# Hybrid transformer layer: recurrent branch, sparse attention, gated feed-forward

A Trainium2 kernel in Tile, and a series of changes to it. Each change is traced through the code, then its result is given.

The kernel keeps activations transposed, with features on the partitions and 288 token columns (256 prompt tokens and 8 sequences of 4). `load_w` streams weights through `raw` tiles, `split` cuts each into a high and a low part on the scalar and the vector or GpSimd engine, and `mm3` sums three products in PSUM. `run` drives generators of matmul units and, at each numbered yield, calls the functions that `at` registered for that step, in the order of registration; the recurrence, block compression and attention run this way between the units. In the attention phase `soft0`, `soft1` and `soft2` compute a softmax in place in a `pr` tile (four slots) over vector, scalar and vector engine, and tensor-engine transposes read it afterwards. Tile derives the waits from the tile accesses, under `tc.manual_schedule()`.

## The inputs

The reference program's inputs, by name, type and shape:

~~~text
x_prompt: float32 [1, 256, 2048]
x_sample: float32 [8, 4, 2048]
cache_kv_cmp: float32 [1, 20, 128, 2, 2, 128]
cache_kv_slc: float32 [1, 20, 128, 2, 2, 128]
cache_kv_win: float32 [1, 8, 256, 2, 2, 128]
state_rnn_h: float32 [1, 8, 1024]
state_rnn_conv: float32 [1, 8, 3, 1024]
state_ffn_conv: float32 [1, 8, 2, 6144]
page_table: int32 [8, 2]
norm_mix: float32 [1, 2048]
w_in: float32 [1, 2048, 8728]
rnn_conv_w: float32 [1, 4, 1024]
rnn_conv_b: float32 [1, 1024]
rnn_wa: float32 [1, 8, 128, 128]
rnn_ba: float32 [1, 1024]
rnn_wx: float32 [1, 8, 128, 128]
rnn_bx: float32 [1, 1024]
rnn_lambda: float32 [1, 1024]
cmp_w: float32 [1, 2, 32, 128, 128]
cmp_pos: float32 [1, 2, 32, 128]
w_proj_rnn: float32 [1, 1024, 2048]
w_proj_att: float32 [1, 1024, 2048]
w_out: float32 [1, 2048, 2048]
norm_ffn: float32 [1, 2048]
ffn_w_gate: float32 [1, 2048, 6144]
ffn_w_up: float32 [1, 2048, 6144]
ffn_conv_w: float32 [1, 3, 6144]
ffn_conv_b: float32 [1, 6144]
ffn_w_down: float32 [1, 6144, 2048]
norm_final: float32 [2048]
~~~

## The kernel

This version passes the check below. Parts that the changes do not touch are left out, as marked.

~~~python
import math
from contextlib import ExitStack
import numpy as np
import concourse.bass as bass
import concourse.tile as tile
from concourse import mybir
from concourse._compat import with_exitstack
F32 = mybir.dt.float32
F32R = mybir.dt.float32r
BF16 = mybir.dt.bfloat16
I32 = mybir.dt.int32
AF = mybir.ActivationFunctionType
ALU = mybir.AluOpType
AX = mybir.AxisListType
PSUM = bass.MemoryType.PSUM
P = 128
D = 2048
NP = 256
NB = 8
TS = 4
NS = NB * TS
N = NP + NS
KD = D // P
DR = 1024
RB = DR // P
NH = 8
NG = 2
HPG = NH // NG
DFF = 6144
FB = DFF // P
NPOOL = 20
EPS = 1e-6
BIG = 1e30
SC = 1.0 / math.sqrt(P)
RW = 3 + NP + NB * (3 + TS)
RC = RW - 3
FW = 2 + NP + NB * (2 + TS)
FC = FW - 2
SLOPE = [2.0 ** -(h + 1) for h in range(NH)]
V_GM, V_GF, V_GL = 0, 16, 32
V_CW, V_CB, V_BA, V_BX, V_LAM = 48, 80, 88, 96, 104
V_FW, V_FB = 112, 256
V_N = 304
C_ID, C_NDP, C_NDC, C_CM, C_SL = 0, 128, 512, 544, 576
C_NDS, C_NDSC, C_SLR, C_REP, C_MP, C_RM = 584, 872, 1000, 1002, 1130, 1134
C_N = 1142
# ... lines 47 to 75 left out
def body(ctx, tc, a, o):
    nc = tc.nc
    V, S, G, T = nc.vector, nc.scalar, nc.gpsimd, nc.tensor
    ctx.enter_context(tc.manual_schedule())
    cst = ctx.enter_context(tc.tile_pool(name="cst", bufs=1))
    wt = ctx.enter_context(tc.tile_pool(name="wt", bufs=3))
    hp = ctx.enter_context(tc.tile_pool(name="hp", bufs=1))
    tmp = ctx.enter_context(tc.tile_pool(name="tmp", bufs=2))
    ps = ctx.enter_context(tc.tile_pool(name="ps", bufs=2, space=PSUM))
    def bank(tag, bufs):
        return lambda: ps.tile([P, 512], F32, tag=tag, name="ps_" + tag, bufs=bufs)
    psg, pss, pst, pso, psb = bank("g", 2), bank("s", 2), bank("t", 1), bank("o", 1), bank("b", 2)
    def pool(name, side="left", bufs=1):
        cm = tc.tile_pool(name=name, bufs=bufs, side=side, reuse_waits="tile")
        return cm, cm.__enter__()
    def close(cm):
        cm.__exit__(None, None, None)
    def w_tiles(src, shape=(8, P)):
        raw = wt.tile([P, *shape], F32, tag="raw", name="raw", bufs=4)
        if src is not None:
            nc.sync.dma_start(raw, src)
        return raw
    def w_parts(raw):
        shape = list(raw.shape)
        wh = wt.tile(shape, F32R, tag="wh", name="wh", bufs=3)
        wl = wt.tile(shape, F32R, tag="wl", name="wl", bufs=3)
        return wh, wl
    srcs = [a[w][j, i] for w, n in (("wxr", RB), ("wgr", RB), ("wq", NH), ("wks", 4), ("wkw", 4))
            for j in range(n) for i in range(2)]
    srcs += [a["wcm"][0, lh, k] for lh in range(2) for k in range(2)] + [a["wgn"]]
    GN = len(srcs) - 1
# ... lines 107 to 119 left out
    def load_w():
        i = at_[0]
        at_[0] += 1
        while len(ready) < min(i + 3, len(srcs)):
            while len(raws) < min(len(ready) + 4, len(srcs)):
                src = srcs[len(raws)]
                raws.append(w_tiles(src, src.shape[1:]))
            n = len(ready)
            if n == GN:
                w = wt.tile([P, KD, 64], F32R, tag="wh", name="wg2", bufs=3)
                V.memset(w[:, :, 24:32].bitcast(F32), 0.0)
                ready.append((w[:, :, 0:24], w[:, :, 32:56], w))
            else:
                ready.append(w_parts(raws[n]))
            split(*ready[n][:2], raws[n], G if n in on_pool else V)
        return ready[i]
    def split(hi, lo, src, eng=V):
        S.activation(hi, src, AF.Copy)
        eng.tensor_sub(lo, src, hi.bitcast(F32))
    def split3(part, src):
        rest = ap.tile([P, 512], F32, tag="rest", name="rest", bufs=2)
        shape = part(0).shape
        r = rest[:, :int(np.prod(shape[1:]))]
        if len(shape) == 3:
            r = r.rearrange("p (a b) -> p a b", b=shape[2])
        elif len(shape) == 4:
            r = r.rearrange("p (a b c) -> p a b c", b=shape[2], c=shape[3])
        S.activation(part(0), src, AF.Copy)
        yield r
        S.activation(part(1), r, AF.Copy)
        V.tensor_sub(part(2), r, part(1))
    def mm3(out, wh, wl, xh, xl, first, last):
        T.matmul(out, wh, xh, start=first, stop=False)
        T.matmul(out, wh, xl, start=False, stop=False)
        T.matmul(out, wl, xh, start=False, stop=last)
    def unit(out, n, xh, xl):
        for i in range(n):
            wh, wl = load_w()
            for k in range(8):
                kk = 8 * i + k
                mm3(out, wh[:, k], wl[:, k], xh[:, kk], xl[:, kk], kk == 0, kk == 8 * n - 1)
            if i < n - 1:
                yield
    late = []
    def run(gens, side=None):
        n = 0
        for g in gens:
            old, late[:] = late[:], []
            for _ in g:
                for f in old:
                    f()
                old, late[:] = late[:], []
                for f in (side or {}).get(n, ()):
                    f()
                n += 1
            late[:] = old + late
    vec = cst.tile([P, V_N], F32, name="vec")
    nc.sync.dma_start(vec[:, V_GM:V_GM + KD], a["vec"][:, V_GM:V_GM + KD])
    cs = cst.tile([P, C_N], F32, name="cs")
    ones = cst.tile([P, P], F32, name="ones")
    V.memset(ones, 1.0)
    mhalf = cst.tile([P, 4], F32, name="mhalf")
    V.memset(mhalf, -0.5)
    warm = tmp.tile([P, 4], F32, tag="rt", name="warm", bufs=1)
    S.activation(warm, mhalf, AF.Copy)
    ident = cs[:, C_ID:C_ID + P]
    def vcol(c, j):
        return vec[:, c + j:c + j + 1]
    hh = hp.tile([P, KD, N], F32R, tag="hh", name="hh")
    hl = hp.tile([P, KD, N], F32R, tag="hl", name="hl")
    def norm_in(x, gcol, hi, lo):
        S.activation(hi, x, AF.Copy, scale=gcol)
        V.scalar_tensor_tensor(lo, x, gcol, hi.bitcast(F32), op0=ALU.mult, op1=ALU.subtract)
    def squares(acc, x, first):
        if first:
            G.tensor_mul(acc[:, :N], x, x)
        else:
            sq = tmp.tile([P, N], F32, tag="sx", name="sq", bufs=3)
            G.tensor_mul(sq, x, x)
            G.tensor_add(acc[:, :N], acc[:, :N], sq)
    def new_acc():
        acc = tmp.tile([P, 384], F32, tag="acc", name="acc", bufs=1)
        V.memset(acc[:, N:], 0.0)
        return acc
    def rms_sum(q, acc, first, last):
        for tb in range(3):
            T.matmul(q[:, tb:tb + 1], acc[:, tb * P:(tb + 1) * P], ones[:, 0:1], start=first and tb == 0, stop=last,
                     skip_group_check=True)
    def rms_diag(q):
        ms = tmp.tile([P, 4], F32, tag="ms", name="ms", bufs=1)
        V.tensor_scalar(ms[:, :3], q[:, :3], 1.0 / D, EPS, op0=ALU.mult, op1=ALU.add)
        rt = tmp.tile([P, 4], F32, tag="rt", name="rt", bufs=1)
        G.tensor_tensor(rt[:, :3], ms[:, :3], mhalf[:, :3], op=ALU.pow)
        dg = tmp.tile([P, 384], F32, tag="dg", name="dg", bufs=1)
        V.tensor_scalar_mul(dg[:, 0:P], ident, rt[:, 0:1])
        S.activation(dg[:, P:2 * P], ident, AF.Copy, scale=rt[:, 1:2])
        V.tensor_scalar_mul(dg[:, 2 * P:], ident, rt[:, 2:3])
        return dg
    def rms_bcast(dg):
        q = pss()
        T.matmul(q[:, :N], ones, dg[:, :N], start=True, stop=True)
        return q
    def rms_rows(q):
        rb = tmp.tile([P, N], F32, tag="rb", name="rb", bufs=1)
        S.activation(rb, q[:, :N], AF.Copy)
        return rb
    xcm, xp = pool("xp", side="right")
    acc = new_acc()
    kz = [psb(), psb(), pst(), pso()]
    for c in range(8):
        xc = xp.tile([P, 2, N], F32, tag="xc", name="xc", bufs=8)
        raw = w_tiles(None)
        wh, wl = w_parts(raw)
        for ks in ((0, 1), (1, 2)) if c == 0 else ((0, 2),):
            nc.sync.dma_start(xc[:, ks[0]:ks[1]], a["x"][:, 2 * c + ks[0]:2 * c + ks[1]])
            nc.sync.dma_start(raw[:, 4 * ks[0]:4 * ks[1]], a["wkc"][c][:, 4 * ks[0]:4 * ks[1]])
        for k2 in range(2):
            k = 2 * c + k2
            norm_in(xc[:, k2], vcol(V_GM, k), hh[:, k], hl[:, k])
            squares(acc, xc[:, k2], k == 0)
            split(wh[:, 4 * k2:4 * k2 + 4], wl[:, 4 * k2:4 * k2 + 4], raw[:, 4 * k2:4 * k2 + 4])
            for j in range(4):
                mm3(kz[j][:, :N], wh[:, 4 * k2 + j], wl[:, 4 * k2 + j], hh[:, k], hl[:, k], k == 0, k == KD - 1)
    nc.sync.dma_start(cs, a["cst"])
    nc.sync.dma_start(vec[:, KD:], a["vec"][:, KD:])
    close(xcm)
    zcm, zp = pool("zp")
    q_sb = zp.tile([P, NH, N], F32, name="q_sb")
    ycm, yp = pool("yp")
    kcm, kp = pool("kp", side="right")
    kv = [(yp if i else kp).tile([P, 4, N], F32, name=f"kv{i}") for i in range(3)]
    gt = yp.tile([56, N], F32, name="gt")
    kc = [yp.tile([P, NG, 9, 16], F32, name=f"kc{c}") for c in range(2)]
    yh = yp.tile([P, RB, N], F32R, name="yh")
    yl = yp.tile([P, RB, N], F32R, name="yl")
    rcm, rp = pool("rp", side="right")
    xr = rp.tile([P, RB, RW], F32, name="xr")
    gr = rp.tile([P, RB, N], F32, name="gr")
    st = rp.tile([P, RB, NB, 3], F32, name="st")
    h0 = rp.tile([P, RB, NB], F32, name="h0")
    A = rp.tile([P, RB, RW], F32, name="A")
    B = rp.tile([P, RB, RW], F32, name="B")
    C = rp.tile([P, RB, RW], F32, name="C")
    orn = rp.tile([P, RB, 36], F32, name="orn")
    nc.gpsimd.dma_start(st, a["rcs"])
    nc.gpsimd.dma_start(h0, a["rh0"])
    rb = None
    def samp(t):
        return t[:, :, 3 + NP:].rearrange("p k (b t) -> p k b t", t=3 + TS)
    def ptok(t):
        return t.rearrange("p (b t) -> p b t", t=TS)
# ... lines 271 to 274 left out
    def xr_out(j, q):
        V.tensor_mul(xr[:, j, 3:3 + NP], q[:, :NP], rb[:, :NP])
        V.tensor_mul(xs[:, j, :, 3:], ptok(q[:, NP:N]), ptok(rb[:, NP:]))
# ... lines 278 to 294 left out
    pt_i = cst.tile([1, 2 * NB], I32, name="pt_i")
    nc.sync.dma_start(pt_i, a["pt"])
    pages = []
    def page(i):
        return bass.ds(pages[i], 1)
    lam = vec[:, V_LAM:V_LAM + 8]
    lt = [rp.tile([P, 8], F32, name=f"lt{i}") for i in range(6)]
    sp4 = rp.tile([P, 8], F32, name="sp4")
    def r_lam0():
        V.tensor_scalar(lt[0], lam, -1.0, None, op0=ALU.mult)
        V.tensor_tensor(lt[1], lam, lt[0], op=ALU.min)
        S.activation(lt[2], lt[1], AF.Exp)
    def r_lam1():
        V.tensor_scalar(lt[3], lt[2], 2.0, None, op0=ALU.add)
        V.reciprocal(lt[3], lt[3])
        V.tensor_mul(lt[3], lt[3], lt[2])
        G.tensor_mul(lt[4], lt[3], lt[3])
        G.memset(lt[5], 1.0 / 19.0)
        for n in (17, 15, 13, 11, 9, 7, 5, 3, 1):
            G.tensor_mul(lt[5], lt[5], lt[4])
            G.tensor_scalar(lt[5], lt[5], 1.0 / n, None, op0=ALU.add)
    def r_lam2():
        G.tensor_mul(lt[5], lt[5], lt[3])
        G.tensor_scalar(lt[5], lt[5], 8.0, None, op0=ALU.mult)
        V.tensor_scalar(lt[0], lt[0], 0.0, 4.0, op0=ALU.max, op1=ALU.mult)
        G.tensor_add(sp4, lt[5], lt[0])
    def unit_xr(j):
        q = psg()
        yield from unit(q[:, :N], 2, hh, hl)
        xr_out(j, q)
        yield
    def unit_gr(j):
        q = psg()
        yield from unit(q[:, :N], 2, hh, hl)
        V.tensor_mul(gr[:, j], q[:, :N], rb)
        yield
    def unit_q(j):
        q = psg()
        yield from unit(q[:, :N], 2, hh, hl)
        V.scalar_tensor_tensor(q_sb[:, j], q[:, :N], SC / SLOPE[j], rb, op0=ALU.mult, op1=ALU.mult)
        yield
    def unit_kv(br, j):
        q = psg()
        yield from unit(q[:, :N], 2, hh, hl)
        V.tensor_mul(kv[br][:, j], q[:, :N], rb)
        if j == 3:
            nc.gpsimd.dma_start(o[f"kv{br}"], kv[br])
        yield
    cvs = {}
    def r_conv0(j):
        cv = tmp.tile([P, RC], F32, tag="cv", name="cv")
        S.activation(cv, xr[:, j, 3:3 + RC], AF.Identity, scale=vcol(V_CW + 24, j), bias=vcol(V_CB, j))
        wab = rp.tile([P, 2, P], F32, tag="wab", name="wab", bufs=2)
        nc.gpsimd.dma_start(wab, a["wab"][j])
        cvs[j] = cv, wab
    def r_conv1(j):
        cv = cvs[j][0]
        for w in range(3):
            V.scalar_tensor_tensor(cv, xr[:, j, w:w + RC], vcol(V_CW + 8 * w, j), cv, op0=ALU.mult, op1=ALU.add)
    def r_gate0(j):
        cv, wab = cvs[j]
        pr, pi = pss(), pss()
        T.matmul(pr[:, :RC], wab[:, 0], cv, start=True, stop=True)
        T.matmul(pi[:, :RC], wab[:, 1], cv, start=True, stop=True)
        cvs[j] = cv, pr, pi
    def r_gate1(j):
        cv, pr, pi = cvs[j]
        S.activation(A[:, j, :RC], pr[:, :RC], AF.Sigmoid, bias=vcol(V_BA, j))
        S.activation(C[:, j, :RC], pi[:, :RC], AF.Sigmoid, bias=vcol(V_BX, j))
        S.activation(A[:, j, :RC], A[:, j, :RC], AF.Tanh, scale=sp4[:, j:j + 1])
        G.tensor_mul(C[:, j, :RC], C[:, j, :RC], cv)
        G.tensor_scalar(B[:, j, :RC], A[:, j, :RC], 1.0, None, op0=ALU.add)
    def r_gate2(j):
        V.reciprocal(B[:, j, :RC], B[:, j, :RC])
    def r_sqrt():
        S.activation(A[:, :, :RC], A[:, :, :RC], AF.Sqrt)
    def r_gelu():
        S.activation(gr, gr, AF.Gelu_apprx_tanh)
    def r_scan0(j):
        V.scalar_tensor_tensor(A[:, j, :RC], A[:, j, :RC], 2.0, B[:, j, :RC], op0=ALU.mult, op1=ALU.mult)
        G.tensor_mul(A[:, j, :RC], A[:, j, :RC], C[:, j, :RC])
        G.tensor_scalar(B[:, j, :RC], B[:, j, :RC], 2.0, -1.0, op0=ALU.mult, op1=ALU.add)
    def r_scan1(j):
        V.tensor_tensor_scan(C[:, j, :NP], B[:, j, :NP], A[:, j, :NP], 0.0, op0=ALU.mult, op1=ALU.add)
    def r_samples():
        for t in range(TS):
            pv = h0 if t == 0 else samp(C)[:, :, :, t - 1]
            V.tensor_mul(samp(C)[:, :, :, t], samp(B)[:, :, :, t], pv)
            V.tensor_add(samp(C)[:, :, :, t], samp(C)[:, :, :, t], samp(A)[:, :, :, t])
        G.tensor_copy(orn[:, :, 0:1], C[:, :, NP - 1:NP])
        G.tensor_copy(orn[:, :, 1:9], samp(C)[:, :, :, TS - 1])
        G.tensor_copy(orn[:, :, 9:12], xr[:, :, NP:NP + 3])
        for j in range(RB):
            G.tensor_copy(orn[:, j, 12:36].rearrange("p (b t) -> p b t", t=3), xs[:, j, :, TS:TS + 3])
        nc.gpsimd.dma_start(o["rnn"], orn)
    def r_out0(j):
        y = gr[:, j]
        V.tensor_mul(y[:, :NP], C[:, j, :NP], y[:, :NP])
        V.tensor_mul(ptok(y[:, NP:]), samp(C)[:, j, :, 0:TS], ptok(y[:, NP:]))
    def r_out1(j):
        split(yh[:, j], yl[:, j], gr[:, j])
    side = {}
    def at(n, f, *args):
        side.setdefault(n, []).append(lambda: f(*args))
# ... lines 399 to 410 left out
    at(34, r_samples)
    run([unit_xr(j) for j in range(2, RB)] + [unit_gr(j) for j in range(RB)] + [unit_q(j) for j in range(NH)], side)
    close(rcm)
    ccm, cp = pool("cp", side="right")
    zero = cp.tile([P, 2], F32R, name="zero")
    V.memset(zero.bitcast(F32), 0.0)
    pos = cp.tile([P, 2, 32], F32, name="pos")
    nc.gpsimd.dma_start(pos, a["pos"])
    def cmp_load(c, b):
        if not pages:
            pages.extend(nc.sync.value_load(pt_i[0:1, i:i + 1], min_val=0, max_val=NPOOL - 1) for i in range(2 * NB))
        sg = cp.tile([P, 2, 16, 16], F32, tag="sg", name="sg", bufs=8)
        for pg in range(2):
            nc.sync.dma_start(sg[:, pg], a["cmp"][page(2 * b + pg), c].rearrange("o p l n -> (o p) l n"))
        sgs[c, b] = sg
    sgs, chs = {}, {}
    def cmp_rows(t, b):
        return t[:, :, 2:290].rearrange("p l (a x s) -> p a l x s", a=2, s=9)[:, :, :, :, b]
    def cmp_prompt(t, g):
        return t[:, :, 2:290].rearrange("p l (n g s) -> p l n g s", g=2, s=9)[:, :, :, g, 8]
    def cmp_tiles(c, lh):
        ch = cp.tile([P, 8, 292], F32R, tag="ch", name="ch", bufs=2)
        cl = cp.tile([P, 8, 292], F32R, tag="cl", name="cl", bufs=2)
        l0 = 8 * lh
        for g in range(NG):
            split(cmp_prompt(ch, g), cmp_prompt(cl, g),
                  kv[0][:, c * 2 + g, :NP].rearrange("p (n l) -> p l n", l=16)[:, l0:l0 + 8, :])
        for k in range(2):
            for g in range(2):
                split(ch[:, :, 290 * k + g], cl[:, :, 290 * k + g], pos[:, c, 16 * k + l0:16 * k + l0 + 8])
        chs[c, lh] = ch, cl
    def cmp_split(c, lh, b):
        (ch, cl), sg = chs[c, lh], sgs[c, b]
        split(cmp_rows(ch, b), cmp_rows(cl, b), sg[:, :, 8 * lh:8 * lh + 8, :])
    def unit_cmp(c):
        pc = psb()
        for lh in range(2):
            for k in range(2):
                wh, wl = load_w()
                ch, cl = chs[c, lh]
                if lh == 0 and k == 0:
                    T.matmul(pc[:, 272:274], wh[:, 0], zero, start=True, stop=False, skip_group_check=True)
                for l in range(8):
                    f = lambda t: t[:, l, 20 * k:20 * k + 272]
                    for n, (w, x) in enumerate(((wh, ch), (wh, cl), (wl, ch))):
                        T.matmul(pc[:, 2 * k:2 * k + 272], w[:, l], f(x), start=lh == 0 and k == 0 and l == 0 and n == 0,
                                 stop=lh == 1 and k == 1 and l == 7 and n == 2, skip_group_check=True)
                if lh == 1 and k == 1:
                    cmp_out(c, pc)
                yield
    def cmp_out(c, pc):
        pb = tmp.tile([P, 2], F32, tag="pb", name="pb")
        V.tensor_copy(pb, pc[:, 0:2])
        V.tensor_add(pb, pc[:, 272:274], pb)
        for g in range(NG):
            V.tensor_scalar(kc[c][:, g, :, 0:15], pc[:, 2:272].rearrange("p (n g s) -> p s n g", s=9, g=2)[:, :, :, g],
                            pb[:, 0:1], None, op0=ALU.add)
    def unit_gn():
        w = load_w()[2]
        q = psg()
        for k in range(KD):
            T.matmul(q[:56, :N], w[:, k, 0:56], hh[:, k], start=k == 0, stop=False)
            T.matmul(q[:56, :N], w[:, k, 0:56], hl[:, k], start=False, stop=k == KD - 1)
        V.tensor_mul(gt, q[:56, :N], rb[:56])
        yield
    V.memset(kc[0], 0.0)
    V.memset(kc[1], 0.0)
    side = {}
    at(0, cmp_tiles, 0, 0)
    at(1, cmp_tiles, 0, 1)
    for b in range(NB):
# ... lines 482 to 493 left out
    mA = mp.tile([P, KD, N], F32, name="mA")
    acm, ap = pool("ap")
    def unit_gate(w, j):
        q = psg()
        yield from unit(q[:, :N], 2, hh, hl)
        th = tmp.tile([P, N], F32, tag="th", name="th")
        V.tensor_mul(th, q[:, :N], rb)
        S.activation(th, th, AF.Tanh, scale=0.5)
        return th
    def part_a(j):
        th = yield from unit_gate(a["wga"], j)
        yield
        q = psg()
        yield from unit(q[:, :N], 1, yh, yl)
        V.scalar_tensor_tensor(mA[:, j], th, 1.0, q[:, :N], op0=ALU.add, op1=ALU.mult)
        yield
    gts = ap.tile([P, 3, 24], F32, name="gts")
    gs = ap.tile([P, 6], F32, name="gs")
    def p_gates():
        gq = pst()
        V.memset(gts, 0.0)
        for tb in range(3):
            n = min(P, N - tb * P)
            T.transpose(gq[:n, tb * 64:tb * 64 + 56], gt[:, tb * P:tb * P + n], ident[:56, :56])
        for tb in range(3):
            n = min(P, N - tb * P)
            S.activation(gts[:n, tb], gq[:n, tb * 64:tb * 64 + 24], AF.Copy)
            V.tensor_add(gts[:n, tb], gq[:n, tb * 64 + 32:tb * 64 + 56], gts[:n, tb])
        S.activation(gts, gts, AF.Tanh, scale=0.5)
        V.tensor_scalar(gts, gts, 0.5, 0.5, op0=ALU.mult, op1=ALU.add)
    def p_rows():
        gq = pst()
        T.matmul(gq[:, :24], cs[:NS, C_REP:C_REP + P], gts[:NS, 2], start=True, stop=True)
        so = ap.tile([P, NB, 16], F32, tag="so", name="so")
        gsr = so.rearrange("p a b -> p (a b)")[:, :24].rearrange("p (x h) -> p x h", h=HPG)
        V.tensor_mul(gsr, gq[:, :24].rearrange("p (x h) -> p x h", h=HPG),
                     cs[:, C_MP:C_MP + HPG].unsqueeze(1).to_broadcast([P, 6, HPG]))
        V.tensor_reduce(gs, gsr, axis=AX.X, op=ALU.add)
    qs = ap.tile([P, NG, NB, 16], F32, name="qs")
    qr = ap.tile([P, NG, NB, 3, 16], BF16, name="qr")
    def p_queries():
        for g in range(NG):
            V.tensor_copy(qs[:, g].rearrange("p b (h t) -> p b h t", t=TS),
                          q_sb[:, g * HPG:(g + 1) * HPG, NP:].rearrange("p h (b t) -> p b h t", t=TS))
    def p_queries3():
        for g in range(NG):
            for r in split3(lambda x: qr[:, g, :, x], qs[:, g]):
                V.tensor_sub(r, qs[:, g], qr[:, g, :, 0])
    vn = ap.tile([P, 2, NG, 2, P], F32, name="vn")
    vs = ap.tile([NS, 2, NG, P], F32, name="vs")
    def p_values(br, g):
        q = psb()
        for tb in range(2):
            T.transpose(q[:, tb * P:(tb + 1) * P], kv[br][:, 2 + g, tb * P:(tb + 1) * P], ident)
        T.transpose(q[:NS, 256:384], kv[br][:, 2 + g, NP:], ident)
        S.activation(vn[:, br - 1, g], q[:, :256].rearrange("p (b e) -> p b e", b=2), AF.Copy)
        S.activation(vs[:, br - 1, g], q[:NS, 256:384], AF.Copy)
    vcs = ap.tile([P, NG, P], F32, name="vcs")
    vcp = ap.tile([P, NH, P], F32, name="vcp")
    def p_cmp_copy():
        vr = pct[:, :P].rearrange("p (h n) -> p h n", n=16)
        for h in range(NH):
            G.tensor_copy(vr[:, h], kc[1][:, h // HPG, 8])
    def p_cmp_values():
        vr = pct[:, :P].rearrange("p (h n) -> p h n", n=16)
        q = pss()
        for g in range(NG):
            T.transpose(q[:, P + g * P:2 * P + g * P], kc[1][:, g, 0:8].rearrange("p b n -> p (b n)"), ident)
        T.transpose(q[:, 0:P], vr.rearrange("p h n -> p (h n)"), ident)
        rest = ap.tile([P, 512], F32, tag="rest", name="vc", bufs=2)
        S.activation(rest[:, :P], q[:, :P], AF.Copy)
        G.tensor_mul(vcp, rest[:, :P].unsqueeze(1).to_broadcast([P, NH, P]),
                     cs[:, C_RM:C_RM + NH].unsqueeze(2).to_broadcast([P, NH, P]))
        S.activation(vcs, q[:, P:3 * P].rearrange("p (g e) -> p g e", g=2), AF.Copy)
    pcs = ap.tile([P, 2, NH, 16], F32, name="pcs")
    t16 = ap.tile([P, 2, NH], F32, name="t16")
    pct = ap.tile([P, NP], F32, name="pct")
    def p_cmp_soft():
        q = pss()
        for h in range(NH):
            for tb in range(2):
                T.matmul(q[:, tb * 128 + h * 16:tb * 128 + h * 16 + 16], q_sb[:, h, tb * P:(tb + 1) * P],
                         kc[0][:, h // HPG, 8], start=True, stop=True)
        for tb in range(2):
            V.tensor_add(pcs[:, tb], q[:, tb * 128:tb * 128 + 128].rearrange("p (h n) -> p h n", n=16),
                         cs[:, C_NDC + 16 * tb:C_NDC + 16 * tb + 16].unsqueeze(1).to_broadcast([P, NH, 16]))
        V.tensor_reduce(t16, pcs, axis=AX.X, op=ALU.max)
        for tb in range(2):
            G.tensor_sub(pcs[:, tb], pcs[:, tb], t16[:, tb].unsqueeze(2).to_broadcast([P, NH, 16]))
            G.tensor_mul(pcs[:, tb], pcs[:, tb], cs[:, C_SL:C_SL + 8].unsqueeze(2).to_broadcast([P, NH, 16]))
    def p_cmp_exp():
        S.activation(pcs, pcs, AF.Exp)
    def p_cmp_mask():
        def rows(tb):
            return cs[:, C_CM + 16 * tb:C_CM + 16 * tb + 16].unsqueeze(1).to_broadcast([P, NH, 16])
        for tb in range(2):
            G.tensor_mul(pcs[:, tb], pcs[:, tb], rows(tb))
    def p_cmp_norm():
        V.tensor_reduce(t16, pcs, axis=AX.X, op=ALU.add)
        V.tensor_scalar(t16, t16, 1e-30, None, op0=ALU.max)
        V.reciprocal(t16, t16)
        V.tensor_mul(t16, t16, gts[:, 0:2, 0:8])
        for tb in range(2):
            G.tensor_mul(pcs[:, tb], pcs[:, tb], t16[:, tb].unsqueeze(2).to_broadcast([P, NH, 16]))
    def p_cmp_turn():
        q = pss()
        for tb in range(2):
            T.transpose(q[:, tb * P:(tb + 1) * P], pcs[:, tb].rearrange("p h n -> p (h n)"), ident)
        S.activation(pct, q[:, :NP], AF.Copy)
    def soft0(key, sp, segs, nd, scale, gates):
        pr = ap.tile([P, 384], F32, tag="pr", name="pr", bufs=4)
        mx = ap.tile([P, 2], F32, tag="mx", name="mx", bufs=4)
        sm = ap.tile([P, 2], F32, tag="sm", name="sm", bufs=4)
        for i, (s0, s1) in enumerate(segs):
            V.tensor_tensor_reduce(pr[:, s0:s1], sp[:, s0:s1], nd[:, s0:s1], 1.0, -3e38, op0=ALU.add, op1=ALU.max,
                                   accum_out=mx[:, i:i + 1])
        V.tensor_scalar(mx[:, :len(segs)], mx[:, :len(segs)], scale, -1.0, op0=ALU.mult, op1=ALU.mult)
        sx[key] = pr, mx, sm, segs, scale, gates
    def soft1(key):
        pr, mx, sm, segs, scale, gates = sx[key]
        for i, (s0, s1) in enumerate(segs):
            S.activation(pr[:, s0:s1], pr[:, s0:s1], AF.Exp, scale=scale, bias=mx[:, i:i + 1], accum_out=sm[:, i:i + 1])
    def soft2(key):
        pr, mx, sm, segs, scale, gates = sx[key]
        n = len(segs)
        V.tensor_scalar(sm[:, :n], sm[:, :n], 1e-30, None, op0=ALU.max)
        V.reciprocal(sm[:, :n], sm[:, :n])
        for i, (s0, s1) in enumerate(segs):
            V.tensor_scalar(pr[:, s0:s1], pr[:, s0:s1], sm[:, i:i + 1], gates[:, i:i + 1], op0=ALU.mult, op1=ALU.mult)
    sx, pts, heads, pTs = {}, {}, {}, {}
    def h_score(h, br):
        g = h // HPG
        sp = pss()
        kT = kv[br][:, g]
        T.matmul(sp[:, 0:128], q_sb[:, h, 0:P], kT[:, 0:P], start=True, stop=True)
        T.matmul(sp[:, 128:384], q_sb[:, h, P:NP], kT[:, 0:NP], start=True, stop=True)
        soft0((h, br), sp, ((0, 128), (128, 384)), cs[:, C_NDP:C_NDP + 384], SLOPE[h], gts[:, 0:2, br * 8 + h])
    def h_turn(h, br):
        q = pst()
        for i in range(3):
            T.transpose(q[:, i * P:(i + 1) * P], sx[h, br][0][:, i * P:(i + 1) * P], ident)
        pTs[h, br] = ap.tile([P, 384], F32, tag="pT", name="pT", bufs=2)
        S.activation(pTs[h, br], q[:, :384], AF.Copy)
    def h_value(h, br):
        g = h // HPG
        if br == 1:
            heads[h] = pso()
        ot, pT = heads[h], pTs[h, br]
        T.matmul(ot[:, :NP], vn[:, br - 1, g, 0], pT[:, 0:NP], start=br == 1, stop=False)
        T.matmul(ot[:, P:NP], vn[:, br - 1, g, 1], pT[:, NP:384], start=False, stop=False)
        if br == 2:
            T.matmul(ot[:, :NP], vcp[:, h], pct, start=False, stop=True)
            S.activation(q_sb[:, h, :NP], ot[:, :NP], AF.Copy)
    def kslc(t, b):
        for pg in range(2):
            nc.sync.dma_start(t[:, pg], a["slk"][page(2 * b + pg)].rearrange("o p g t -> (o p) g t"))
    def vslc(t, b):
        for pg in range(2):
            nc.sync.dma_start(t[:, pg], a["slv"][page(2 * b + pg)].rearrange("o p g t -> (o p) g t"))
    def kwin(t, b):
        nc.sync.dma_start(t, a["wik"][b])
    def vwin(t, b):
        nc.sync.dma_start(t, a["wiv"][b])
    def s_load(kind, load, b):
        sx["raw", kind, b] = ap.tile([P, 2, NG, P], F32, tag="kt", name="kt", bufs=3)
        load(sx["raw", kind, b], b)
    def s_parts0(kind, b):
        raw = sx["raw", kind, b]
        k3 = ap.tile([P, 3, 2, NG, P], BF16, tag="k3", name="k3", bufs=3)
        g = split3(lambda x: k3[:, x], raw)
        G.tensor_sub(next(g), raw, k3[:, 0])
        sx[kind, b] = k3, g
    def s_parts1(kind, b):
        k3, g = sx[kind, b]
        for _ in g:
            pass
    def s_key(br, b):
        if b == 3:
            sx["ss"] = ap.tile([P, NG, 2, NB, 16], F32, tag="ss", name="ss")
# ... lines 673 to 685 left out
    def s_soft(br, g):
        ss = sx["ss"][:, g].rearrange("p a b r -> p (a b r)")
        sp = pss()
        for pg in range(2):
            T.transpose(sp[:, pg * P:(pg + 1) * P], ss[:, pg * P:(pg + 1) * P], ident)
        T.matmul(sp[:, 256:288], qs[:, g].rearrange("p b r -> p (b r)"), kv[br][:, g, NP:], start=True, stop=True)
        soft0(("p", br, g), sp, ((0, 288),), cs[:, C_NDS:C_NDS + 288], cs[:, C_SLR + g:C_SLR + g + 1],
              gs[:, br * 2 + g:br * 2 + g + 1])
    def s_turn(br, g):
# ... lines 695 to 699 left out
        pT = ap.tile([P, 2, NB, 3, 16], BF16, tag=f"pTs{br}{g}", name="pTs")
        pN = ap.tile([NS, NB, 16], F32, tag=f"pNs{br}{g}", name="pNs")
# ... lines 702 to 707 left out
    def s_turn1(br, g):
        for _ in pts[br, g][2]:
            pass
    def s_cmp_soft(g):
        sp = pss()
        T.matmul(sp[:, :P], qs[:, g].rearrange("p b r -> p (b r)"), kc[0][:, g, 0:8].rearrange("p b n -> p (b n)"),
                 start=True, stop=True)
        soft0(("c", g), sp, ((0, 128),), cs[:, C_NDSC:C_NDSC + P], cs[:, C_SLR + g:C_SLR + g + 1], gs[:, g:g + 1])
    pcT = ap.tile([P, NG, NB, 16], F32, name="pcT")
    def s_cmp_turn():
        qt = pss()
        for g in range(NG):
            T.transpose(qt[:, g * P:(g + 1) * P], sx["c", g][0][:, :P], ident)
        V.tensor_copy(pcT, qt[:, :256].rearrange("p (g b r) -> p g b r", g=2, r=16))
    def s_first():
        sx["o"] = [psb()[:, :384].rearrange("p (b x r) -> p b x r", b=NB, x=3) for _ in range(NG)]
        for g in range(NG):
            ot = sx["o"][g]
            T.matmul(ot[:, :, 0], vcs[:, g], pcT[:, g], start=True, stop=False, skip_group_check=True)
            for br in (1, 2):
                T.matmul(ot[:, :, 0], vs[:, br - 1, g], pts[br, g][1], start=False, stop=False, skip_group_check=True)
    def s_value(br, b):
        v3 = sx[f"v{br}", b][0]
        for g in range(NG):
            for pg in range(2):
                for x in range(3):
                    T.matmul(sx["o"][g][:, b], v3[:, x, pg, g], pts[br, g][0][:, pg, b], start=False,
                             stop=br == 2 and pg == 1 and x == 2, skip_group_check=True)
    def s_last():
        for g in range(NG):
            dst = q_sb[:, g * HPG:(g + 1) * HPG, NP:].rearrange("p h (b t) -> p b h t", t=TS)
            so = ap.tile([P, NB, 16], F32, tag="so", name="so")
            S.activation(so, sx["o"][g][:, :, 2], AF.Copy)
            V.tensor_add(so, sx["o"][g][:, :, 1], so)
            V.tensor_add(dst, sx["o"][g][:, :, 0].rearrange("p b (h t) -> p b h t", t=TS),
                         so.rearrange("p b (h t) -> p b h t", t=TS))
    side = {}
    for b in range(NB):
        for n, kind, load, use, br in ((1, "k1", kslc, s_key, 1), (9, "k2", kwin, s_key, 2),
                                       (26, "v1", vslc, s_value, 1), (34, "v2", vwin, s_value, 2)):
            at(n + b, s_load, kind, load, b)
            at(n + b + 2, s_parts0, kind, b)
            at(n + b + 3, s_parts1, kind, b)
            at(n + b + 4, use, br, b)
    at(0, p_queries)
    at(0, p_values, 1, 0)
    at(1, p_values, 1, 1)
    at(0, p_gates)
    at(1, p_queries3)
    at(2, p_values, 2, 0)
    at(3, p_values, 2, 1)
    at(3, p_cmp_soft)
    at(3, p_cmp_copy)
    at(4, p_rows)
    at(5, p_cmp_exp)
    at(5, p_cmp_mask)
    at(6, p_cmp_values)
    at(7, p_cmp_norm)
    at(9, p_cmp_turn)
    at(13, s_cmp_turn)
    for i in range(2 * NH):
        n, h, br = 4 + int(i * 2.5), i // 2, 1 + i % 2
        at(n, h_score, h, br)
        at(n + 1, soft1, (h, br))
        at(n + 2, soft2, (h, br))
        at(n + 4, h_turn, h, br)
        at(n + 5, h_value, h, br)
    for g in range(NG):
        for n, key, first, last in ((13, ("p", 1, g), (s_soft, 1, g), (s_turn, 1, g)),
                                    (21, ("p", 2, g), (s_soft, 2, g), (s_turn, 2, g)),
                                    (9, ("c", g), (s_cmp_soft, g), None)):
            at(n + g, *first)
            at(n + g + 1, soft1, key)
            at(n + g + 2, soft2, key)
            if last:
                at(n + g + 4, *last)
                at(n + g + 5, s_turn1, *last[1:])
    side.setdefault(30, []).insert(0, s_first)
    at(46, s_last)
    run([part_a(j) for j in range(KD)], side)
    close(acm)
    close(ycm)
    fcm, fp = pool("fp", side="right")
    x2 = fp.tile([P, KD, N], F32, name="x2")
    fco = fp.tile([P, FB, 18], F32, name="fco")
    for c in range(4):
        nc.gpsimd.dma_start(x2[:, 4 * c:4 * c + 4], a["x"][:, 4 * c:4 * c + 4])
    fst = fp.tile([P, FB, 2 * NB], F32, name="fst")
    nc.gpsimd.dma_start(fst, a["fst"])
    ucm, up = pool("up")
    mh = up.tile([P, KD, N], F32R, name="mh")
    ml = up.tile([P, KD, N], F32R, name="ml")
    oh = up.tile([P, NH, N], F32R, name="oh")
    ol = up.tile([P, NH, N], F32R, name="ol")
    def o_parts():
        for h in range(NH):
            split(oh[:, h], ol[:, h], q_sb[:, h])
    def part_b(j):
        th = yield from unit_gate(a["wgb"], j)
        yield
        q = psg()
        yield from unit(q[:, :N], 1, oh, ol)
        m = tmp.tile([P, N], F32, tag="sx", name="m", bufs=3)
        V.scalar_tensor_tensor(m, th, 1.0, q[:, :N], op0=ALU.add, op1=ALU.mult)
        G.tensor_add(m, m, mA[:, j])
        late.append(lambda: split(mh[:, j], ml[:, j], m))
        yield
    run([part_b(j) for j in range(KD)], {0: [o_parts]})
    h2h = hp.tile([P, KD, N], F32R, tag="hh", name="h2h")
    h2l = hp.tile([P, KD, N], F32R, tag="hl", name="h2l")
    acc = new_acc()
    def unit_o(j):
        q = psg()
        yield from unit(q[:, :N], 2, mh, ml)
        V.scalar_tensor_tensor(x2[:, j], q[:, :N], 0.5, x2[:, j], op0=ALU.mult, op1=ALU.add)
        late.append(lambda: o_next(j))
        yield
    def o_next(j):
        norm_in(x2[:, j], vcol(V_GF, j), h2h[:, j], h2l[:, j])
        squares(acc, x2[:, j], j == 0)
    run([unit_o(j) for j in range(KD)])
    close(ucm)
    close(zcm)
    gcm, gp = pool("gp")
    gh = gp.tile([P, FB // 2, N], F32R, name="gh")
    gl = gp.tile([P, FB // 2, N], F32R, name="gl")
    def ffn_gate(f, qg):
        u = tmp.tile([P, FW], F32, tag="sx", name="u", bufs=3)
# ... lines 836 to 842 left out
        cv = tmp.tile([P, FW], F32, tag="cv", name="cv")
# ... lines 844 to 848 left out
    def ffn_conv(f, u, cv):
        for w in range(2):
            V.scalar_tensor_tensor(cv[:, :FC], u[:, w:w + FC], vcol(V_FW + 48 * w, f), cv[:, :FC], op0=ALU.mult, op1=ALU.add)
        S.activation(cv[:, :FC], cv[:, :FC], AF.Gelu_apprx_tanh)
    def ffn_up(i, qu, cv):
        t = tmp.tile([P, N], F32, tag="th", name="t")
        V.tensor_mul(t, qu[:, :N], rb)
        V.tensor_mul(t[:, :NP], t[:, :NP], cv[:, :NP])
        V.tensor_mul(ptok(t[:, NP:]), ptok(t[:, NP:]), cv[:, 2 + NP:].rearrange("p (b t) -> p b t", t=2 + TS)[:, :, 0:TS])
        late.append(lambda: split(gh[:, i], gl[:, i], t))
    def unit_ffn(f, i):
        qg = psg()
        yield from unit(qg[:, :N], 2, h2h, h2l)
        cv = ffn_gate(f, qg)
        yield
        qu = psg()
        yield from unit(qu[:, :N], 2, h2h, h2l)
        ffn_up(i, qu, cv)
        yield
    def flush():
        for f in late:
            f()
        late.clear()
# ... lines 872 to 890 left out
    def unit_d(hf, j, post):
        q = psg()
        yield from unit(q[:, :N], 3, gh, gl)
        V.tensor_add(x2[:, j], q[:, :N], x2[:, j])
        if post:
            post(j)
        yield
    run([unit_ffn(f, f) for f in range(1, FB // 2)])
    run([unit_d(0, j, None) for j in range(KD)])
    run([unit_ffn(f, f - FB // 2) for f in range(FB // 2, FB)])
    nc.gpsimd.dma_start(o["ffn"], fco)
    acc = new_acc()
    ex = tmp.tile([P, 384], F32, tag="dg", name="ex", bufs=1)
    V.memset(ex[:, N:], 0.0)
    def post(j):
        if j == KD - 1:
            S.activation(ex[:, :N], x2[:, j], AF.Square)
        else:
            squares(acc, x2[:, j], j == 0)
        S.activation(x2[:, j], x2[:, j], AF.Copy, scale=vcol(V_GL, j))
    run([unit_d(1, j, post) for j in range(KD)])
    qn = pst()
    rms_sum(qn, acc, True, False)
    rms_sum(qn, ex, False, True)
    q = rms_bcast(rms_diag(qn))
    rb = rms_rows(q)
    for j in range(KD):
        if j % 8 in (3, 6, 7):
            G.tensor_mul(x2[:, j], x2[:, j], rb)
        else:
            V.tensor_mul(x2[:, j], x2[:, j], q[:, :N])
        if j == 0 or j % 2 == 1:
            j0 = max(j - 1, min(j, 1))
            (nc.sync if j % 4 == 1 else nc.scalar).dma_start(o["y"][:, j0:j + 1], x2[:, j0:j + 1])
    close(gcm)
    close(fcm)
    close(mcm)
def _ca(v):
    return np.ascontiguousarray(v)
def _blocks(w):
    k, m = w.shape
    return _ca(w.reshape(k // 1024, 8, P, m // P, P).transpose(3, 0, 2, 1, 4))
def _cols(v, n):
    return v.reshape(n, P).T
def pack(i):
    f = {k: np.asarray(v) for k, v in i.items()}
    r = {}
    x = np.concatenate([f["x_prompt"][0], f["x_sample"].reshape(NS, D)], 0)
    r["x"] = _ca(x.T.reshape(KD, P, N).transpose(1, 0, 2))
# ... lines 940 to 946 left out
    cut = np.cumsum([0, 1024, 1024, 1024, 512, 512, 512, 24, 2048, 2048])
    xr, gr, q, kc, ks, kw, gn, ga, gb = [w[:, cut[n]:cut[n + 1]] for n in range(9)]
    r["wkc"] = _ca(kc.reshape(8, 2, P, 4, P).transpose(0, 2, 1, 3, 4)).reshape(8, P, 8, P)
    for n, v in (("wxr", xr), ("wgr", gr), ("wq", q), ("wks", ks), ("wkw", kw), ("wga", ga), ("wgb", gb)):
        r[n] = _blocks(v)
# ... lines 952 to 976 left out
OUTS = {
# ... lines 978 to 980 left out
def unpack(g):
    y = g["y"].transpose(2, 1, 0).reshape(N, D)
    res = [_ca(y[:NP]).reshape(1, NP, D), _ca(y[NP:]).reshape(NB, TS, D)]
    kv = [g[f"kv{i}"].transpose(2, 1, 0).reshape(N, 2, NG, P) for i in range(3)]
    p = [_ca(k[:NP]).reshape(1, 1, NP, 2, NG, P) for k in kv]
    s = [_ca(k[NP:]).reshape(1, NB, TS, 2, NG, P) for k in kv]
    s[2] = np.concatenate([g["win"].reshape(1, NB, NP - TS, 2, NG, P), s[2]], 2)
    rn = g["rnn"].transpose(2, 1, 0).reshape(36, DR)
    ff = g["ffn"].transpose(2, 1, 0).reshape(18, DFF)
    p += [_ca(rn[0]).reshape(1, 1, DR), _ca(rn[9:12]).reshape(1, 1, 3, DR), _ca(ff[:2]).reshape(1, 1, 2, DFF)]
    s += [_ca(rn[1:9]).reshape(1, NB, DR), _ca(rn[12:]).reshape(1, NB, 3, DR), _ca(ff[2:]).reshape(1, NB, 2, DFF)]
    return tuple(res + p + s)
def kernel(**inputs):
# ... lines 994 to 998 left out
    for name, v in packed.items():
        arrays[f"in_{name}_dram"] = v
        a[name] = nc.dram_tensor(f"in_{name}_dram", v.shape, mybir.dt.from_np(v.dtype), kind="ExternalInput").ap()
    for name, shape in OUTS.items():
        o[name] = nc.dram_tensor(f"out_{name}_dram", shape, F32, kind="ExternalOutput").ap()
# ... lines 1004 to 1008 left out
~~~

## The check

Each version is built for the chip and then run in the instruction-level simulator with its race detector on. The run must end, and the outputs must be finite and agree with the reference within bounds. A version can fail by a data race (a PSUM bank conflict among them), a semaphore race, a deadlock, NaN or inf, wrong values, a read of memory that it has not written, or a refusal by the build. The simulator fills memory that was never written with NaN and refuses most reads of bytes that still belong to an earlier tile. Tile gives a tile its slot at its first write; tiles of one tag take their slots in the order in which the code first writes them, while other ready work may be reordered; a deadlock over slots is found when the kernel is built.

## Change 1, to the kernel above

~~~diff
--- before.py
+++ after.py
@@ -560,10 +560,8 @@
         for g in range(NG):
             T.transpose(q[:, P + g * P:2 * P + g * P], kc[1][:, g, 0:8].rearrange("p b n -> p (b n)"), ident)
         T.transpose(q[:, 0:P], vr.rearrange("p h n -> p (h n)"), ident)
-        rest = ap.tile([P, 512], F32, tag="rest", name="vc", bufs=2)
-        S.activation(rest[:, :P], q[:, :P], AF.Copy)
-        G.tensor_mul(vcp, rest[:, :P].unsqueeze(1).to_broadcast([P, NH, P]),
-                     cs[:, C_RM:C_RM + NH].unsqueeze(2).to_broadcast([P, NH, P]))
+        for h in range(NH):
+            V.tensor_scalar_mul(vcp[:, h], q[:, :P], cs[:, C_RM + h:C_RM + h + 1])
         S.activation(vcs, q[:, P:3 * P].rearrange("p (g e) -> p g e", g=2), AF.Copy)
     pcs = ap.tile([P, 2, NH, 16], F32, name="pcs")
     t16 = ap.tile([P, 2, NH], F32, name="t16")
@@ -742,6 +740,21 @@
             V.tensor_add(dst, sx["o"][g][:, :, 0].rearrange("p b (h t) -> p b h t", t=TS),
                          so.rearrange("p b (h t) -> p b h t", t=TS))
     side = {}
+    at(0, p_queries)
+    at(0, p_values, 1, 0)
+    at(1, p_values, 1, 1)
+    at(0, p_gates)
+    at(1, p_queries3)
+    at(2, p_values, 2, 0)
+    at(3, p_values, 2, 1)
+    at(4, p_cmp_soft)
+    at(4, p_cmp_copy)
+    at(6, p_cmp_exp)
+    at(6, p_cmp_mask)
+    at(7, p_cmp_values)
+    at(8, p_cmp_norm)
+    at(10, p_cmp_turn)
+    at(11, p_rows)
     for b in range(NB):
         for n, kind, load, use, br in ((1, "k1", kslc, s_key, 1), (9, "k2", kwin, s_key, 2),
                                        (26, "v1", vslc, s_value, 1), (34, "v2", vwin, s_value, 2)):
@@ -749,22 +762,6 @@
             at(n + b + 2, s_parts0, kind, b)
             at(n + b + 3, s_parts1, kind, b)
             at(n + b + 4, use, br, b)
-    at(0, p_queries)
-    at(0, p_values, 1, 0)
-    at(1, p_values, 1, 1)
-    at(0, p_gates)
-    at(1, p_queries3)
-    at(2, p_values, 2, 0)
-    at(3, p_values, 2, 1)
-    at(3, p_cmp_soft)
-    at(3, p_cmp_copy)
-    at(4, p_rows)
-    at(5, p_cmp_exp)
-    at(5, p_cmp_mask)
-    at(6, p_cmp_values)
-    at(7, p_cmp_norm)
-    at(9, p_cmp_turn)
-    at(13, s_cmp_turn)
     for i in range(2 * NH):
         n, h, br = 4 + int(i * 2.5), i // 2, 1 + i % 2
         at(n, h_score, h, br)
@@ -775,13 +772,14 @@
     for g in range(NG):
         for n, key, first, last in ((13, ("p", 1, g), (s_soft, 1, g), (s_turn, 1, g)),
                                     (21, ("p", 2, g), (s_soft, 2, g), (s_turn, 2, g)),
-                                    (9, ("c", g), (s_cmp_soft, g), None)):
+                                    (24, ("c", g), (s_cmp_soft, g), None)):
             at(n + g, *first)
             at(n + g + 1, soft1, key)
             at(n + g + 2, soft2, key)
             if last:
                 at(n + g + 4, *last)
                 at(n + g + 5, s_turn1, *last[1:])
+    at(29, s_cmp_turn)
     side.setdefault(30, []).insert(0, s_first)
     at(46, s_last)
     run([part_a(j) for j in range(KD)], side)
@@ -919,9 +917,8 @@
             G.tensor_mul(x2[:, j], x2[:, j], rb)
         else:
             V.tensor_mul(x2[:, j], x2[:, j], q[:, :N])
-        if j == 0 or j % 2 == 1:
-            j0 = max(j - 1, min(j, 1))
-            (nc.sync if j % 4 == 1 else nc.scalar).dma_start(o["y"][:, j0:j + 1], x2[:, j0:j + 1])
+        if j % 2 == 1:
+            (nc.sync if j % 4 == 1 else nc.scalar).dma_start(o["y"][:, j - 1:j + 1], x2[:, j - 1:j + 1])
     close(gcm)
     close(fcm)
     close(mcm)
~~~

The change builds `vcp` on the vector engine directly from PSUM, reorders the `p_` steps, moves the `("c", g)` softmaxes to 24 and `s_cmp_turn` to 29, and stores `y` in pairs. Two things are to be checked: whether every `pr` slot is released in time for the `soft0` that next takes it, and whether `p_rows` writes `gs` before any `soft2` reads it.

`pr` has `bufs=4`. A tile is held from `soft0` to its turn: `h_turn` four steps after `h_score`, `s_turn` four after `s_soft`, `s_cmp_turn` at 29. Up to step 23 no more than four are held at once. At step 24 `(3, 2)`, `("p", 2, 0)`, `("p", 2, 1)` and `(4, 1)` hold all four when `s_cmp_soft(0)` needs one. `h_turn(3, 2)` at 25 frees it. Its operand was finished by `soft2` at 23, so the transposes need nothing queued behind the waiting vector instruction. `s_turn(2, 0)` at 25 precedes `s_cmp_soft(1)`. At 26 `h_score(4, 2)` waits likewise for `s_turn(2, 1)`, whose `soft2` was issued at 24. `h_turn(4, 1)` at 28 serves `h_score(5, 1)` at 29, after which `s_cmp_turn` frees two. No wait closes on itself.

`p_rows` writes `gs` at step 11 from the `gts` of step 0. The first `soft2` that takes gates from `gs` is `("p", 1, 0)` at 15; the `"c"` ones follow at 26 and 27.

`pct` is turned at 10, before `h_value(0, 2)` at 11. `pcT` is written at 29, before `s_first` at 30. Odd `j` stores columns `j - 1` and `j`, covering all 16.

Verdict: it passes the check.

Result: the version passed the check.

## Change 2, on top of change 1

~~~diff
--- before.py
+++ after.py
@@ -772,7 +772,7 @@
     for g in range(NG):
         for n, key, first, last in ((13, ("p", 1, g), (s_soft, 1, g), (s_turn, 1, g)),
                                     (21, ("p", 2, g), (s_soft, 2, g), (s_turn, 2, g)),
-                                    (24, ("c", g), (s_cmp_soft, g), None)):
+                                    (9, ("c", g), (s_cmp_soft, g), None)):
             at(n + g, *first)
             at(n + g + 1, soft1, key)
             at(n + g + 2, soft2, key)
~~~

The change moves the `("c", g)` softmax steps from 24 back to 9 and leaves `s_cmp_turn` at 29. Two things are to be checked: whether `p_rows` writes `gs` before `soft2` of `("c", g)` reads it, and whether the four `pr` slots serve every `soft0` issued between `s_cmp_soft` and `s_cmp_turn`.

`p_rows` is registered for step 11, above the loop over `b`. `soft2` of `("c", 0)` now falls at 9 + 0 + 2 = 11 and that of `("c", 1)` at 12. `run` calls a step's functions in registration order, so `V.tensor_reduce(gs, gsr, ...)` is issued before either read. This place holds.

The `pr` tiles of `("c", 0)` and `("c", 1)` are first written at 9 and 10 and are read by `s_cmp_turn` at 29, so they keep two of the four slots for some twenty steps. After step 11 the others belong to `(1, 1)` and `(1, 2)`. `h_turn(1, 1)` at 13 passes one to `s_soft(1, 0)`, and `h_turn(1, 2)` at 15 passes one to `h_score(2, 1)` of step 14.

`s_soft(1, 1)`, also of step 14, then finds none. `("p", 1, 0)` must still go through `soft2` at 15 and `(2, 1)` through `soft2` at 16. Those are vector instructions behind the blocked `V.tensor_tensor_reduce`, in a queue that the Trainium skill's PSUM page gives as strict FIFO. The circle is closed at step 14; `raw` tiles whose `split` subtraction runs on `V` stay held behind it as well.

Verdict: it deadlocks.

Result: the version deadlocked.

~~~text
DeadlockException: Deadlock detected!
Tile raw_4525 (needed by I-4526, InstDMACopy from kernel.py::96) is waiting for a slot of tag 'raw' (without tag= or offset=, a tile's tag is its name) of pool 'wt' (bufs=4); all of that tag's slots are held by raw_4237, raw_4312, raw_4386, raw_4448.
Tile pr_4380 (needed by I-4383, InstCustomDveAnt from kernel.py::606) is waiting for a slot of tag 'pr' (without tag= or offset=, a tile's tag is its name) of pool 'ap' (bufs=4); all of that tag's slots are held by pr_4023, pr_4096, pr_4306, pr_4369.
If the tiles on a line above must be live at the same time, raise bufs= for their tag or give some of them another tag.
  line 1001, in kernel: with tile.TileContext(nc) as tc:
~~~

## Change 3, on top of change 1

~~~diff
--- before.py
+++ after.py
@@ -433,7 +433,7 @@
         cl = cp.tile([P, 8, 292], F32R, tag="cl", name="cl", bufs=2)
         l0 = 8 * lh
         for g in range(NG):
-            split(cmp_prompt(ch, g), cmp_prompt(cl, g),
+            split(cmp_rows(ch, 8)[:, g], cmp_rows(cl, 8)[:, g],
                   kv[0][:, c * 2 + g, :NP].rearrange("p (n l) -> p l n", l=16)[:, l0:l0 + 8, :])
         for k in range(2):
             for g in range(2):
~~~

The change makes `cmp_tiles` write the prompt's columns of `ch` and `cl` through `cmp_rows` at index 8, sliced by `g`, instead of through `cmp_prompt`. Two things are to be checked: whether the shifted window in `unit_cmp` pairs each prompt block with the next block of its own group, and whether `cmp_out` reads prompt columns in the order in which they were written.

In `unit_cmp`, `k = 0` adds `ch` columns 0 to 271 into `pc` columns 0 to 271, and `k = 1` adds columns 20 to 291 into `pc` columns 2 to 273. A `pc` column m from 2 to 271 therefore joins `ch` column m with column m + 18. `cmp_prompt` puts block n of group g at 2 + 18n + 9g + 8, so 18 columns on is block n + 1 of the same group. `cmp_rows(ch, 8)[:, g]` unpacks `(a x s)` with `a=2, s=9` and puts block x at 2 + 144g + 9x + 8. There 18 columns on is block x + 2, and group 0's block 14, at 136, meets group 1's block 0, at 154.

`cmp_out` still reads `(n g s)`. For group 1, prompt, block 0 it takes column 2 + 9 + 8 = 19, where group 0's block 1 now stands. Group 1's own block 0 is at 154, which is read as group 0's block 8.

`kc[c][:, g, 8]` is thus wrong in pairing and in order. `p_cmp_soft` scores it and `p_cmp_copy` takes values from it, so the prompt tokens get wrong values. The cached columns, indices 0 to 7, are untouched.

Verdict: it gives wrong values.

Result: the version gave wrong values.

~~~text
output 0 (1, 256, 2048): relative error 5.546e-01 (under 2e-2 is asked for); farthest at (0, 104, 1651): 15.664775848388672 for -13.178781509399414
output 1 (8, 4, 2048): relative error 1.730e-06 (under 2e-2 is asked for); farthest at (7, 2, 329): 8.282946586608887 for 8.282872200012207
output 2 (1, 1, 256, 2, 2, 128): relative error 4.479e-07 (under 2e-2 is asked for); farthest at (0, 0, 127, 1, 0, 75): 8.33313274383545 for 8.333124160766602
output 3 (1, 1, 256, 2, 2, 128): relative error 4.483e-07 (under 2e-2 is asked for); farthest at (0, 0, 22, 0, 1, 42): 3.8915820121765137 for 3.891589641571045
output 4 (1, 1, 256, 2, 2, 128): relative error 4.486e-07 (under 2e-2 is asked for); farthest at (0, 0, 186, 1, 0, 54): 0.638741672039032 for 0.6387495994567871
[cut]
~~~

## Change 4, on top of change 1

~~~diff
--- before.py
+++ after.py
@@ -463,7 +463,7 @@
         V.tensor_copy(pb, pc[:, 0:2])
         V.tensor_add(pb, pc[:, 272:274], pb)
         for g in range(NG):
-            V.tensor_scalar(kc[c][:, g, :, 0:15], pc[:, 2:272].rearrange("p (n g s) -> p s n g", s=9, g=2)[:, :, :, g],
+            V.tensor_scalar(kc[c][:, g, :, 0:15], pc[:, 2:272].rearrange("p (n s g) -> p s n g", s=9, g=2)[:, :, :, g],
                             pb[:, 0:1], None, op0=ALU.add)
     def unit_gn():
         w = load_w()[2]
~~~

The change regroups the columns of `pc` that `cmp_out` reads, from `(n g s)` to `(n s g)`. Two things are to be checked: whether the sliced view of `pc` has the shape of `kc[c][:, g, :, 0:15]`, and whether each column it picks holds the block, group and sequence that `kc` expects there, given how `ch` and `cl` are laid out.

`pc[:, 2:272]` has 270 columns. Either grouping gives n = 15 with `s=9, g=2`, and after `-> p s n g` and `[:, :, :, g]` the view is [128, 9, 15]. `kc[c][:, g, :, 0:15]` has the same shape, so the instruction builds.

The columns differ. `cmp_prompt` writes group g, block n at 2 + 18n + 9g + 8. `cmp_rows` writes sequence b at 2 + 144a + 9x + b, so the nine sequences lie next to each other. `unit_cmp` keeps that order, since its shift of 18 moves by one block. The read `(n s g)` takes column 2 + 18n + 2s + g instead of 2 + 18n + 9g + s. For g = 0, s = 1 the offset in the block is 2, which holds sequence 2. For g = 0, s = 8, the prompt, it is 16 = 9 + 7, group 1 of sequence 7. For g = 1, s = 0 it is 1, group 0 of sequence 1.

Only offsets 0 and 17 agree. `p_cmp_soft` reads `kc` at index 8 and `s_cmp_soft` at 0 to 7, so prompt and sample tokens both attend to foreign blocks and come out wrong.

Verdict: it gives wrong values.

Result: the version gave wrong values.

~~~text
output 0 (1, 256, 2048): relative error 3.168e-01 (under 2e-2 is asked for); farthest at (0, 87, 579): 11.633479118347168 for -3.9871907234191895
output 1 (8, 4, 2048): relative error 4.308e-01 (under 2e-2 is asked for); farthest at (4, 1, 469): -23.42034912109375 for 4.474103927612305
output 2 (1, 1, 256, 2, 2, 128): relative error 4.479e-07 (under 2e-2 is asked for); farthest at (0, 0, 127, 1, 0, 75): 8.33313274383545 for 8.333124160766602
output 3 (1, 1, 256, 2, 2, 128): relative error 4.483e-07 (under 2e-2 is asked for); farthest at (0, 0, 22, 0, 1, 42): 3.8915820121765137 for 3.891589641571045
output 4 (1, 1, 256, 2, 2, 128): relative error 4.486e-07 (under 2e-2 is asked for); farthest at (0, 0, 186, 1, 0, 54): 0.638741672039032 for 0.6387495994567871
[cut]
~~~

## Change 5, to the kernel above

~~~diff
--- before.py
+++ after.py
@@ -742,6 +742,21 @@
             V.tensor_add(dst, sx["o"][g][:, :, 0].rearrange("p b (h t) -> p b h t", t=TS),
                          so.rearrange("p b (h t) -> p b h t", t=TS))
     side = {}
+    at(0, p_queries)
+    at(0, p_values, 1, 0)
+    at(1, p_values, 1, 1)
+    at(0, p_gates)
+    at(1, p_queries3)
+    at(2, p_values, 2, 0)
+    at(3, p_values, 2, 1)
+    at(4, p_cmp_soft)
+    at(4, p_cmp_copy)
+    at(6, p_cmp_exp)
+    at(6, p_cmp_mask)
+    at(7, p_cmp_values)
+    at(8, p_cmp_norm)
+    at(10, p_cmp_turn)
+    at(11, p_rows)
     for b in range(NB):
         for n, kind, load, use, br in ((1, "k1", kslc, s_key, 1), (9, "k2", kwin, s_key, 2),
                                        (26, "v1", vslc, s_value, 1), (34, "v2", vwin, s_value, 2)):
~~~

The change registers the fifteen `p_` steps before the loop over `b`, some at later step numbers, while the existing registrations stay. Two things are to be checked: whether `pct` holds the values that `p_cmp_values` and `h_value` each expect when they read it, and whether `pcs` passes through `p_cmp_exp` exactly once after the last `p_cmp_soft`.

`p_cmp_copy` now runs at steps 3 and 4 and fills `pct` with the same columns of `kc[1]` both times. `p_cmp_values` reads `pct` at 6 and 7. `p_cmp_turn` overwrites it with probabilities only at 9 and 10, and the first `h_value` with `br == 2`, that of head 0, comes at 6 + 5 = 11. Each reader of `pct` finds the right kind of content.

`pcs` is rebuilt from the scores by `p_cmp_soft` at 3 and again at 4. The retained registration runs `p_cmp_exp` and `p_cmp_mask` at 5, and the added one runs them at 6, with no `p_cmp_soft` between. `S.activation(pcs, pcs, AF.Exp)` works in place, so the second pass takes the exponential of weights already exponentiated: 1 becomes 2.718 and 0.01 becomes 1.010, where the ratio should be 100.

`p_cmp_norm` at 7 and 8 divides by the sum of these flattened weights and cannot restore them. `pct` then carries wrong probabilities into `T.matmul(ot[:, :NP], vcp[:, h], pct, ...)`, and the prompt's attention has wrong values.

Verdict: it gives wrong values.

Result: the version gave wrong values.

~~~text
output 0 (1, 256, 2048): relative error 2.808e-01 (under 2e-2 is asked for); farthest at (0, 220, 1623): -0.21787063777446747 for 14.915507316589355
output 1 (8, 4, 2048): relative error 1.730e-06 (under 2e-2 is asked for); farthest at (7, 2, 329): 8.282946586608887 for 8.282872200012207
output 2 (1, 1, 256, 2, 2, 128): relative error 4.479e-07 (under 2e-2 is asked for); farthest at (0, 0, 127, 1, 0, 75): 8.33313274383545 for 8.333124160766602
output 3 (1, 1, 256, 2, 2, 128): relative error 4.483e-07 (under 2e-2 is asked for); farthest at (0, 0, 22, 0, 1, 42): 3.8915820121765137 for 3.891589641571045
output 4 (1, 1, 256, 2, 2, 128): relative error 4.486e-07 (under 2e-2 is asked for); farthest at (0, 0, 186, 1, 0, 54): 0.638741672039032 for 0.6387495994567871
[cut]
~~~

## Change 6, on top of change 1

~~~diff
--- before.py
+++ after.py
@@ -433,7 +433,7 @@
         cl = cp.tile([P, 8, 292], F32R, tag="cl", name="cl", bufs=2)
         l0 = 8 * lh
         for g in range(NG):
-            split(cmp_prompt(ch, g), cmp_prompt(cl, g),
+            split(cmp_rows(ch, 8)[:, g], cmp_rows(cl, 8)[:, g],
                   kv[0][:, c * 2 + g, :NP].rearrange("p (n l) -> p l n", l=16)[:, l0:l0 + 8, :])
         for k in range(2):
             for g in range(2):
@@ -463,7 +463,7 @@
         V.tensor_copy(pb, pc[:, 0:2])
         V.tensor_add(pb, pc[:, 272:274], pb)
         for g in range(NG):
-            V.tensor_scalar(kc[c][:, g, :, 0:15], pc[:, 2:272].rearrange("p (n g s) -> p s n g", s=9, g=2)[:, :, :, g],
+            V.tensor_scalar(kc[c][:, g, :, 0:15], pc[:, 2:272].rearrange("p (n s g) -> p s n g", s=9, g=2)[:, :, :, g],
                             pb[:, 0:1], None, op0=ALU.add)
     def unit_gn():
         w = load_w()[2]
~~~

The change writes the prompt's columns of `ch` and `cl` through `cmp_rows` at index 8, and regroups the columns that `cmp_out` reads from `pc` as `(n s g)`. Two things are to be checked: whether the regrouped read matches the column order of both prompt and cached sequences, and whether the shifted window in `unit_cmp` joins neighbouring blocks of one group and sequence.

`cmp_split` still writes cached sequence b at column 2 + 144a + 9x + b, and the prompt now goes to 2 + 144g + 9x + 8. Both layouts keep nine sequences side by side. `cmp_out` takes 2 + 18n + 2s + g. For group 0, sequence 1, block 0 that is column 4, which holds cached sequence 2. For the prompt in group 0, block 0, it is column 18 = 2 + 9 + 7, cached sequence 7. For the prompt in group 1, block 0, it is column 19 = 2 + 9 + 8, group 0's block 1; the wanted block stands at 154. Of all of them only group 0 of cached sequence 0 is still read from its own columns.

The window of `unit_cmp` joins column m with m + 18, that is, position x with x + 2. In the version it starts from, prompt blocks of one group are 18 columns apart, so that is the next block. Here they are 9 apart: block x meets block x + 2, and group 0's block 14, at 136, meets group 1's block 0, at 154.

`p_cmp_soft` takes `kc` at index 8 and `s_cmp_soft` at 0 to 7, so prompt and sample tokens both get wrong values.

Verdict: it gives wrong values.

Result: the version gave wrong values.

~~~text
output 0 (1, 256, 2048): relative error 5.076e-01 (under 2e-2 is asked for); farthest at (0, 57, 436): -19.113502502441406 for 6.325360298156738
output 1 (8, 4, 2048): relative error 4.179e-01 (under 2e-2 is asked for); farthest at (4, 2, 548): 6.993585586547852 for 27.649213790893555
output 2 (1, 1, 256, 2, 2, 128): relative error 4.479e-07 (under 2e-2 is asked for); farthest at (0, 0, 127, 1, 0, 75): 8.33313274383545 for 8.333124160766602
output 3 (1, 1, 256, 2, 2, 128): relative error 4.483e-07 (under 2e-2 is asked for); farthest at (0, 0, 22, 0, 1, 42): 3.8915820121765137 for 3.891589641571045
output 4 (1, 1, 256, 2, 2, 128): relative error 4.486e-07 (under 2e-2 is asked for); farthest at (0, 0, 186, 1, 0, 54): 0.638741672039032 for 0.6387495994567871
[cut]
~~~
